# A change to a kernel

A Trainium2 kernel in Tile. Each change is traced through the code before it is run; then its result is given, and at the end why.

## The inputs

From the reference program:

~~~python
D_MODEL = 1024
BATCH = 1
SEQ = 256
DEPTH = 2
HEAD_DIM = 64
GDN_WIDTH = 3 * D_MODEL // 8
CONV_WIDTH = D_MODEL // 4
FOX_WIDTH = D_MODEL - GDN_WIDTH - CONV_WIDTH
MIX_WIDTH = GDN_WIDTH + CONV_WIDTH + FOX_WIDTH
GDN_HEADS = GDN_WIDTH // HEAD_DIM
FOX_HEADS = FOX_WIDTH // HEAD_DIM
GDN_SHORT_CONV = 4
GDN_CHUNK = 64
CONV_KERNEL = 31
FOX_BLOCK = 128
FFN_DENSE = ((8 * D_MODEL // 3 + 127) // 128) * 128
N_EXPERTS = 8
TOP_K = 2
FFN_EXPERT = 7 * D_MODEL // 2
MOE_BLOCK = 128
N_DENSE = (DEPTH + 1) // 2
N_MOE = DEPTH // 2
DEEPNORM_ALPHA = (2 * DEPTH) ** 0.25
DEEPNORM_BETA = (8 * DEPTH) ** -0.25
LN_EPS = 1e-5
NORM_EPS = 1e-6
IN_SIZES = (GDN_WIDTH, GDN_WIDTH, GDN_WIDTH, GDN_HEADS, GDN_HEADS, GDN_WIDTH,
            2 * CONV_WIDTH,
            FOX_WIDTH, FOX_WIDTH, FOX_WIDTH, FOX_HEADS)
IN_COLS = sum(IN_SIZES)
CHUNK = 64
WINDOW = 128
WIN_CHUNKS = WINDOW // CHUNK
BAND = (WIN_CHUNKS + 1) * CHUNK
ATTN_WIDTH = D_MODEL // 2
LRU_WIDTH = D_MODEL
def setup_inputs(seed=0):
    out = dict(first_inputs(seed))
    for name, value in second_inputs(seed + 1).items():
        if name != "x":
            out[name + "_2"] = value
    return out
def setup_inputs(seed=0):
    import zlib
    import numpy as np
    out = dict(_drawn_inputs(seed))
    spreads = {}
    factors = {'gdn_norm_w': 3.478,
     'cnv_dw_b': 3.565,
     'cnv_ln_g': 3.551,
     'cnv_ln_b': 7.442,
     'gate_bias_2': 3.543,
     'attn_sinks_2': 23.894,
     'lru_ba_2': 8.0,
     'lru_bx_2': 4.388,
     'mem_norm_2': 8.0,
     'conv_b_2': 2.873,
     'ffn2_norm_2': 4.315}
    for name, (base, spread) in spreads.items():
        noise = np.random.default_rng([zlib.crc32(name.encode()), seed]).standard_normal(out[name].shape)
        drawn = base * np.exp(spread * noise) if base else spread * noise
        out[name] = jnp.asarray(drawn.astype(out[name].dtype))
    for name, factor in factors.items():
        out[name] = (out[name] * factor).astype(out[name].dtype)
    return out
~~~

## The kernel

This version passes the check below. Parts that the changes do not touch are left out, as marked.

~~~python
import math
from contextlib import ExitStack
import numpy as np
import concourse.bass as bass
import concourse.tile as tile
from concourse import mybir
F32 = mybir.dt.float32
F32R = mybir.dt.float32r
BF16 = mybir.dt.bfloat16
I32 = mybir.dt.int32
AF = mybir.ActivationFunctionType
ALU = mybir.AluOpType
AX = mybir.AxisListType
PSUM = bass.MemoryType.PSUM
T = 256
D = 1024
KD = 8
FF = 2816
KF = 22
FE = 3584
NE = 8
ALPHA = 4.0 ** 0.25
CH = 2048
NEG = -1.0e30
LEVELS = (16, 32)
# ... lines 26 to 28 left out
    same = (j // 64) == (c // 64)
# ... lines 30 to 73 left out
C_OFF, C_ARR = _consts()
C_N = C_OFF["mL"][0]
C_F = (C_ARR.shape[1] - C_N) // 128
MASKS = ("mL", "mA", "mC") + tuple(f"M{b}" for b in LEVELS) + tuple(f"M_same{b}" for b in LEVELS + (64,))
def _cols(v):
    return np.ascontiguousarray(np.asarray(v).reshape(-1, 128).T)
# ... lines 80 to 88 left out
        cols[f"cdw{l}"] = g("cnv_dw_w")[l].reshape(31, 2, 128).transpose(2, 1, 0).reshape(128, 62)
        for n in ("cnv_dw_b", "cnv_ln_g", "cnv_ln_b", "ln_mix_g", "ln_mix_b", "ln_ffn_g", "ln_ffn_b"):
            cols[f"{n}{l}"] = _cols(g(n)[l])
        z6 = np.zeros(6, np.float32)
        rows[f"sbias{l}"] = np.concatenate([g("gdn_dt_bias")[l], z6, g("fox_f_bias")[l]])
        rows[f"alog{l}"] = np.concatenate([g("gdn_a_log")[l], z6, z6])
        for n in ("ffn1_norm", "mix_norm", "gate_bias", "conv_b", "lru_ba", "lru_bx", "lru_lambda",
                  "mem_norm", "ffn2_norm"):
            cols[f"{n}_2{l}"] = _cols(g(n + "_2")[l])
        cols[f"cw2{l}"] = g("conv_w_2")[l].reshape(4, 8, 128).transpose(2, 1, 0).reshape(128, 32)
        rows[f"sinks{l}"] = g("attn_sinks_2")[l]
    cols["final_norm"] = _cols(g("final_norm_2"))
    rows["sgn"] = np.concatenate([np.ones(6), -np.ones(12)]).astype(np.float32)
    return cols, rows
def _pack(d, axis):
    offs, arrs, o = {}, [], 0
    for k, v in d.items():
        n = v.shape[-1]
        offs[k] = (o, n)
        arrs.append(v)
        o += n
    return offs, np.ascontiguousarray(np.concatenate(arrs, axis))
_SHAPES = {
    'mix_scale': (2, 1024), 'gdn_conv_w': (2, 4, 1152), 'gdn_a_log': (2, 6), 'gdn_dt_bias': (2, 6),
    'gdn_norm_w': (2, 64), 'cnv_dw_w': (2, 31, 256), 'cnv_dw_b': (2, 256), 'cnv_ln_g': (2, 256),
    'cnv_ln_b': (2, 256), 'fox_f_bias': (2, 6), 'ln_mix_g': (2, 1024), 'ln_mix_b': (2, 1024),
    'ln_ffn_g': (2, 1024), 'ln_ffn_b': (2, 1024), 'ffn1_norm_2': (2, 1024), 'mix_norm_2': (2, 1024),
    'gate_bias_2': (2, 3072), 'attn_sinks_2': (2, 8), 'conv_w_2': (2, 4, 1024), 'conv_b_2': (2, 1024),
    'lru_ba_2': (2, 1024), 'lru_bx_2': (2, 1024), 'lru_lambda_2': (2, 1024), 'mem_norm_2': (2, 1024),
    'ffn2_norm_2': (2, 1024), 'final_norm_2': (1024,),
}
_z = {k: np.zeros(s, np.float32) for k, s in _SHAPES.items()}
_c, _r = _params(_z)
P_OFF, _pa = _pack(_c, 1)
R_OFF, _ra = _pack(_r, 0)
P_N, R_N = _pa.shape[1], _ra.shape[0]
SMALL = {
    'x': (128, KD, T), 'mem': (128, KD, T), 'cst': C_ARR.shape, 'pc': (128, P_N), 'pr': (1, R_N),
    'wrt': (128, KD, NE), 'lru': (2, 2, 128, 8, 64),
}
STREAM = {
    's1': 2 * D * 3218 + 2 * D * D + 3 * D * FF,
    'sm': NE * 3 * D * FE,
    's2': 2 * (D * 6400 + 512 * D + D * D + 512 * D + D * D + D * D + 6 * D * FF),
}
RAW = 4
NG2 = 12
CS = 1024
FIRST = 768
NHL = 4
NU = {'br': 32, 'm': 16, 'w': 18}
PSB = {'mm': 3, 'sm': 2, 'fx': 2, 'st': 1}
QPERM = [0, 4, 1, 5, 2, 6, 3, 7]
class K:
    def __init__(self, tc, nc, a, ctx):
        self.tc, self.nc, self.a, self.ctx = tc, nc, a, ctx
        self.log = {s: [] for s in STREAM}
        self.pos = {s: 0 for s in STREAM}
        self.cur = None
        ep = lambda **kw: ctx.enter_context(tc.tile_pool(**kw))
        self.base = ep(name="base", bufs=1)
        self.wp = ep(name="wp", bufs=1)
        self.pm = ep(name="pm", bufs=1, space=PSUM)
        self.ph = None
    def act(self, out, in_, func, bias=0.0, scale=1.0, **kw):
        if func == AF.Copy:
            return self.nc.scalar.activation(out, in_, func, scale=scale, **kw)
        return self.nc.scalar.activation(out, in_, func, bias=bias, scale=scale, **kw)
    def tt(self, out, a, b, op):
        return self.nc.vector.tensor_tensor(out=out, in0=a, in1=b, op=op)
    def ts(self, out, a, s1, op0, s2=None, op1=None):
        if op1 is None:
            return self.nc.vector.tensor_scalar(out=out, in0=a, scalar1=s1, scalar2=None, op0=op0)
        return self.nc.vector.tensor_scalar(out=out, in0=a, scalar1=s1, scalar2=s2, op0=op0, op1=op1)
    def stt(self, out, a, s, b, op0, op1):
        return self.nc.vector.scalar_tensor_tensor(out=out, in0=a, scalar=s, in1=b, op0=op0, op1=op1)
    def mm(self, out, l, r, start, stop, **kw):
        return self.nc.tensor.matmul(out, lhsT=l, rhs=r, start=start, stop=stop, skip_group_check=True, **kw)
    def mm3(self, out, lp, rp, start, stop):
        (lh, ll), (rh, rl) = lp, rp
        self.mm(out, lh, rh, start, False)
        self.mm(out, lh, rl, False, False)
        self.mm(out, ll, rh, False, stop)
    def tr(self, out, in_):
        n = in_.shape[0]
        return self.nc.tensor.transpose(out, in_, self.c("ident")[:n, :n])
    def split(self, h, l, src, scale=None):
        if scale is None:
            self.act(h, src, AF.Copy)
            self.tt(l, src, h.bitcast(F32), ALU.subtract)
        else:
            self.act(h, src, AF.Copy, scale=scale)
            self.stt(l, src, scale, h.bitcast(F32), ALU.mult, ALU.subtract)
    def c(self, n):
        o, w = C_OFF[n]
        return self.cst[:, o:o + w]
    def p(self, n, i=None):
        o, w = P_OFF[n]
        return self.pc[:, o:o + w] if i is None else self.pc[:, o + i:o + i + 1]
    def r(self, n):
        o, w = R_OFF[n]
        return self.pr[:, o:o + w]
    def setup(self):
        nc, a = self.nc, self.a
        self.pc = self.base.tile([128, P_N], F32, name="pc")
        self.pr = self.base.tile([128, R_N], F32, name="pr")
        self.cst = self.base.tile([128, C_N], F32, name="cst")
        self.wrt = self.base.tile([128, KD, NE], F32, name="wrt")
        self.ready = False
    def setup2(self):
        if self.ready:
            return
        self.ready = True
        nc, a = self.nc, self.a
        nc.scalar.dma_start(out=self.pc, in_=a['pc'])
        nc.scalar.dma_start(out=self.cst, in_=a['cst'][:, :C_N])
        nc.scalar.dma_start(out=self.pr, in_=a['pr'].to_broadcast([128, R_N]))
        f = self.base.tile([128, C_F, 128], F32, name="mk", tag="xz", bufs=2)
        nc.scalar.dma_start(out=f.rearrange("p a b -> p (a b)"), in_=a['cst'][:, C_N:])
        nc.scalar.dma_start(out=self.wrt, in_=a['wrt'])
        self.fmask = f
    def setup3(self):
        if self.ready == 2:
            return
        self.setup2()
        self.ready = 2
        nc, f = self.nc, self.fmask
        self.identb = self.base.tile([128, 128], BF16, name="identb")
        nc.vector.tensor_copy(out=self.identb, in_=self.c("ident"))
        t = self.base.tile([128, len(MASKS), 128], BF16, name="mkb")
        nc.gpsimd.tensor_copy(out=t, in_=f[:, :len(MASKS)])
        self.masks = {n: t[:, i] for i, n in enumerate(MASKS)}
        sel = self.base.tile([128, 512], F32R, name="selt")
        self.act(sel, f[:, len(MASKS):].rearrange("p a b -> p (a b)"), AF.Copy)
        self.selc = sel[:, :18]
        self.selq = sel[:, 128:].rearrange("p (i c) -> p i c", i=3)
        w = lambda n, m: self.base.tile([128, m], F32, name=n)
        self.negA, self.cdw, self.gnm = [], [], []
        self.hb = {n: [] for n in ("lru_ba", "lru_bx", "gate_bias")}
        lam, e, t = w("lam", 2 * KD), w("lspe", 2 * KD), w("lsp", 2 * KD)
        for l in range(2):
            nc.vector.tensor_copy(out=lam[:, l * KD:l * KD + KD], in_=self.p(f"lru_lambda_2{l}"))
        self.act(e, lam, AF.Abs)
        self.act(e, e, AF.Exp, scale=-1.0)
        self.act(e, e, AF.Ln, bias=self.c("one"))
        self.ts(t, lam, -1.0, ALU.mult, 0.0, ALU.max)
        self.tt(t, t, e, ALU.add)
        self.ts(t, t, -4.0, ALU.mult)
        self.lsp = [t[:, l * KD:l * KD + KD] for l in range(2)]
        for l in range(2):
            t = w(f"negA{l}", 18)
            self.act(t, self.r(f"alog{l}"), AF.Exp)
            self.negA.append(t)
            t = w(f"cdwh{l}", 62)
            self.ts(t, self.p(f"cdw{l}"), 0.5, ALU.mult)
            self.cdw.append(t)
            t = w(f"gnm{l}", 3)
            self.ts(t, self.p(f"mix_scale{l}")[:, 0:3], self.p(f"gnw{l}"), ALU.mult)
            self.gnm.append(t)
            for n in self.hb:
                t = w(f"{n}{l}", P_OFF[f"{n}_2{l}"][1])
                self.ts(t, self.p(f"{n}_2{l}"), 0.5, ALU.mult)
                self.hb[n].append(t)
    def run_pieces(self, st, pieces, pre=None):
        i = 0
        while i < len(pieces):
            n, j = 0, i
            while j < len(pieces) and n + pieces[j][4] <= (FIRST if pre and not i else CH):
                n += pieces[j][4]
                j += 1
            raw = self.load_chunk(st, pieces[i:j], n) if i or not pre else pre
            o = 0
            while i < j:
                w, m = 0, i
                while m < j and w + pieces[m][4] <= CS:
                    w += pieces[m][4]
                    m += 1
                hi = self.wp.tile([128, CS], F32R, name="hi", tag="hi", bufs=NHL)
                lo = self.wp.tile([128, CS], F32R, name="lo", tag="lo", bufs=NHL)
                self.act(hi[:, :w], raw[:, o:o + w], AF.Copy)
                self.tt(lo[:, :w], raw[:, o:o + w], hi[:, :w].bitcast(F32), ALU.subtract)
                o += w
                w = 0
                for q in pieces[i:m]:
                    yield q, (hi[:, w:w + q[4]], lo[:, w:w + q[4]])
                    w += q[4]
                i = m
    def raw(self):
        return self.wp.tile([128, CH], F32, name="raw", tag="raw", bufs=RAW)
    def load_chunk(self, st, pieces, n):
        off = self.pos[st]
        self.pos[st] += 128 * n
        self.log[st].append((tuple(pieces), off, n))
        raw = self.raw()
        src = self.a[st][off:off + 128 * n].rearrange("(p n) -> p n", p=128)
        self.nc.sync.dma_start(out=raw[:, :n], in_=src)
        return raw
    def bank(self, tag="mm", shape=(2, 256), dt=F32):
        return self.pm.tile([128] + list(shape), dt, name="ps_" + tag, tag=tag, bufs=PSB[tag])
    def sb(self, shape, name, dt=F32, bufs=1):
        return self.ph.tile([128] + list(shape), dt, name=name, tag=name, bufs=bufs)
    def projS(self, st, groups, K_, rhs, evict, korder=None, hook=None, pre=None):
        order = korder or list(range(K_))
        pieces = [(n, ix, k * 128, c0, 128) for g in groups for k in order for (n, ix, c0) in g]
        it = self.run_pieces(st, pieces, pre)
        i0 = 0
        for g in groups:
            banks = [self.bank() for _ in range((len(g) + 1) // 2)]
            for n, k in enumerate(order):
                rp = rhs(k)
                for j in range(len(g)):
                    _, lp = next(it)
                    self.mm3(banks[j // 2][:, j % 2], lp, rp, start=(n == 0 and (j % 2 == 0)), stop=(n == K_ - 1))
            if hook:
                hook()
            for j in range(0, len(g), 2):
                n = min(2, len(g) - j)
                evict(i0 + j, n, banks[j // 2][:, :n])
            i0 += len(g)
    def projM(self, st, name, idx, col0, w, K_, lhs, evict):
        pieces = [(name, idx, k * 128, col0, w) for k in range(K_)]
        it = self.run_pieces(st, pieces)
        banks = [self.bank(shape=(512,)) for _ in range(2)]
        for k in range(K_):
            lh, ll = lhs(k)
            _, rp = next(it)
            for t in range(2):
                s = slice(t * 128, t * 128 + 128)
                self.mm3(banks[t][:, :w], (lh[:, s], ll[:, s]), rp, start=(k == 0), stop=(k == K_ - 1))
        for t in range(2):
            evict(t, banks[t][:, :w])
    def stats(self, n, mean):
        st = self.bank("st", shape=(2, 2))
        keep = {}
        def mms(c, src, start, stop):
            for t in range(2):
                self.mm(st[:, t, c:c + 1], src[:, t * 128:t * 128 + 128], self.c("one"), start=start and t == 0, stop=stop)
        def add(c, z):
            last = c == n - 1
            if mean:
                if c == 0:
                    keep['z'] = z
# ... lines 331 to 333 left out
                else:
                    acc = keep.get('za')
                    if acc is None:
                        acc = keep['za'] = self.base.tile([128, T], F32, name="sz", tag="sz", bufs=1)
                    self.tt(acc, keep['z'], z, ALU.add)
                    keep['z'] = acc
            if c == 0:
                keep['q'] = self.base.tile([128, T], F32, name="sq", tag="sq", bufs=1)
# ... lines 342 to 351 left out
    def rstd(self, var, name):
        o = self.small([2], name + "_r")
        self.nc.gpsimd.tensor_tensor(out=o, in0=var, in1=self.c("mhalf"), op=ALU.pow)
        return o
    def small(self, shape, name, dt=F32, bufs=2):
        return self.base.tile([128] + list(shape), dt, name=name, tag=name, bufs=bufs)
    def ln_finish(self, st, n, eps):
# ... lines 359 to 368 left out
        for i, col in enumerate((r, mr)):
            for t in range(2):
                self.mm(b[:, i, t * 128:t * 128 + 128], col[:, t:t + 1].to_broadcast([128, 128]), self.c("ident"),
                        start=(i == 0 and t == 0), stop=True)
        return b
    def rms_finish(self, st, n=D):
        v = self.small([2], "rms_v")
        self.ts(v, st[:, :2, 1], 1.0 / n, ALU.mult, 1e-6, ALU.add)
        r = self.rstd(v, "rms")
        b = self.bank("sm", shape=(T,))
        for t in range(2):
            self.mm(b[:, t * 128:t * 128 + 128], r[:, t:t + 1].to_broadcast([128, 128]), self.c("ident"),
                    start=(t == 0), stop=True)
        R = self.small([T], "R", bufs=2)
        self.act(R, b, AF.Copy)
        return R, r
    def new_x(self, name):
        return self.base.tile([128, KD, T], F32, name=name, tag="xz", bufs=2)
    def new_hl(self):
        h = self.base.tile([128, KD, T], F32R, name="xh", tag="xh", bufs=1)
        l = self.base.tile([128, KD, T], F32R, name="xl", tag="xl", bufs=1)
        return h, l
    def tmp(self, name="tmp", shape=(T,), dt=F32):
        return self.base.tile([128] + list(shape), dt, name=name, tag="tmp", bufs=8)
    def xhl(self, k):
        return self.xh[:, k], self.xl[:, k]
    def phase(self):
        return self.tc.tile_pool(name="phase", bufs=1)
    def ffn(self, st, n1, n3, n2, idx, evict, R=None):
        h = self.ph.tile([128, KF, T], F32R, name="ffh", tag="ffh", bufs=1)
        l = self.ph.tile([128, KF, T], F32R, name="ffl", tag="ffl", bufs=1)
        def ev(i, n, ps):
            f = i // 2
            if R is not None:
                ab = self.sb([2, T], "ffab", bufs=3)
                self.tt(ab, ps, R[:, None, :].to_broadcast([128, 2, T]), ALU.mult)
            else:
                ab = ps
            s = self.tmp("ffs")
            self.act(s, ab[:, 0], AF.Silu)
            self.tt(s, s, ab[:, 1], ALU.mult)
            self.split(h[:, f], l[:, f], s)
        g0 = PSB['mm']
        fs = [list(range(g0))] + [[f] for f in range(g0, KF)]
        groups = [[(n, idx, f * 128) for f in g for n in (n1, n3)] for g in fs]
        self.projS(st, groups, KD, self.xhl, ev)
        groups = [[(n2, idx, 0), (n2, idx, 128)]] + [[(n2, idx, c * 128)] for c in range(2, KD)]
        self.projS(st, groups, KF, lambda k: (h[:, k], l[:, k]), evict)
    def resid_ln(self):
        z = self.new_x("z")
        st, add = self.stats(KD, True)
        x = self.x
        def ev(c0, n, ps):
            for i in range(n):
                c = c0 + i
                self.stt(z[:, c], x[:, c], ALPHA, ps[:, i], ALU.mult, ALU.add)
                add(c, z[:, c])
        return z, st, ev
    def ln_apply(self, z, b, gname, bname, hl=True, gain=None):
        x = self.new_x("x")
        h, l = self.new_hl() if hl else (None, None)
        st, add = self.stats(KD, False) if gain else (None, None)
        for c in range(KD):
            t1 = self.tmp()
            self.tt(t1, z[:, c], b[:, 0], ALU.mult)
            self.tt(t1, t1, b[:, 1], ALU.add)
            self.act(x[:, c], t1, AF.Identity, bias=self.p(bname, c), scale=self.p(gname, c))
            if gain:
                add(c, x[:, c])
            if hl:
                self.split(h[:, c], l[:, c], x[:, c], self.p(gain, c) if gain else None)
        self.x, self.xh, self.xl = x, h, l
        return st
    def ffn_block1(self, l):
        with self.phase() as self.ph:
            z, st, ev = self.resid_ln()
            self.ffn('s1', 'ffn_w1', 'ffn_w3', 'ffn_w2', l, ev)
            b = self.ln_finish(st, D, 1e-5)
            self.ln_apply(z, b, f"ln_ffn_g{l}", f"ln_ffn_b{l}")
    def resid_rms(self, scale, gain):
        z = self.new_x("z")
        st, add = self.stats(KD, False)
        x = self.x
        h, l = self.new_hl() if gain else (None, None)
        def ev(c0, n, ps):
            for i in range(n):
                c = c0 + i
                self.stt(z[:, c], ps[:, i], scale, x[:, c], ALU.mult, ALU.add)
                add(c, z[:, c])
                if gain:
                    self.split(h[:, c], l[:, c], z[:, c], self.p(gain, c))
        return z, st, h, l, ev
    def softmax_T(self, segs, sink=None, scale=1.0):
        ns = len(segs)
        m = self.small([2], "fmx", bufs=4)
        sm = self.small([2], "fsum", bufs=4)
        pp = self.ph.tile([128, 2, T], F32, name="fp", tag="fp", bufs=2)
        for j, (s, n) in enumerate(segs):
            self.nc.vector.tensor_reduce(out=m[:, j:j + 1], in_=s, axis=AX.X, op=ALU.max, negate=sink is None)
        if sink is not None:
            self.ts(m[:, :ns], m[:, :ns], sink, ALU.max, -1.0, ALU.mult)
        elif scale != 1.0:
            self.ts(m[:, :ns], m[:, :ns], scale, ALU.mult)
        for j, (s, n) in enumerate(segs):
            self.act(pp[:, j, :n], s, AF.Exp, bias=m[:, j:j + 1], scale=scale, accum_out=sm[:, j:j + 1])
        if sink is not None:
            es = self.small([2], "fes", bufs=4)
            self.act(es[:, :ns], m[:, :ns], AF.Exp, bias=sink)
            self.tt(sm[:, :ns], sm[:, :ns], es[:, :ns], ALU.add)
        self.nc.vector.reciprocal(sm[:, :ns], sm[:, :ns])
        pt = self.bank("fx", shape=(4, 128))
        i = 0
        for j, (s, n) in enumerate(segs):
            self.ts(pp[:, j, :n], pp[:, j, :n], sm[:, j:j + 1], ALU.mult)
            for kt in range(n // 128):
                self.tr(pt[:, i], pp[:, j, kt * 128:kt * 128 + 128])
                i += 1
        sT = self.ph.tile([128, 4, 128], F32, name="fpT", tag="fpT", bufs=3)
        self.act(sT[:, :i], pt[:, :i], AF.Copy)
        out, i = [], 0
        for s, n in segs:
            out.append(sT[:, i:i + n // 128])
            i += n // 128
        return out
    def mixer1(self, l, first=False):
        with self.phase() as self.ph:
            self._mixer1(l, first)
    def _mixer1(self, l, first):
        nc = self.nc
        x = self.x
        W = 'w_in'
        n0 = dict(q=0, k=384, v=768, gate=1164, ga=1548, gb=1804, fq=2060, fk=2444, fv=2828)
        cols = lambda n, m: [(W, l, n0[n] + i * 128) for i in range(m)]
        qkv = [self.g2("qkv") for _ in range(3)]
        fb = self.new_x("fb")
        gl, fq, fk = fb[:, 0:2], fb[:, 2:5], fb[:, 5:8]
        uu = self.sb([2, T], "uu")
        fv = self.sb([2, 384], "fv")
        G = self.sb([5, T], "G")
        def ev_qkv(i0, n, ps):
            for j in range(n):
                i = i0 + j
                if i < 2:
                    self.act(gl[:, i], ps[:, j], AF.Tanh, scale=0.5)
                    continue
                i -= 2
                acc = self.tmp("cacc")
                self.act(acc, ps[:, j], AF.Copy, scale=self.p(f"gcw{l}", i * 4 + 3))
                for s in (1, 2, 3):
                    self.stt(acc[:, s:], ps[:, j, :T - s], self.p(f"gcw{l}", i * 4 + 3 - s), acc[:, s:], ALU.mult, ALU.add)
                self.act(qkv[i // 3][:, i % 3], acc, AF.Silu)
        cl = cols('gb', 2) + cols('q', 9)
        pre = None
        if first:
            pre = self.load_chunk('s1', [(n, ix, 0, c0, 128) for (n, ix, c0) in cl[:6]], FIRST)
            self.load_rest()
            self.split_x()
        self.projS('s1', [cl[:6], cl[6:8], cl[8:10], cl[10:]], KD, self.xhl, ev_qkv, hook=self.setup2, pre=pre)
        self.setup3()
        a1 = self.small([2, 18], "a1", bufs=1)
        bc = lambda r: r[:, None, :].to_broadcast([128, 2, 18])
        def ev_v(t, ps):
            self.act(fv[:, t], ps[:, :384], AF.Copy)
            self.tt(a1[:, t], ps[:, 384:402], self.r(f"sbias{l}"), ALU.add)
        self.projM('s1', 'w_in_v', l, 0, 402, KD, self.xhl, ev_v)
        self.tt(a1, a1, bc(self.r("sgn")), ALU.mult)
        e1 = self.small([2, 18], "e1", bufs=1)
        self.act(e1, a1, AF.Abs)
        self.act(e1, e1, AF.Exp, scale=-1.0)
        self.act(e1, e1, AF.Ln, bias=self.c("one"))
        self.stt(a1, a1, 0.0, e1, ALU.max, ALU.add)
        val = self.small([2, 18], "val", bufs=1)
        self.stt(val, a1, -1.0, bc(self.negA[l]), ALU.mult, ALU.mult)
        g, lnb, logf = val[:, :, 0:6], val[:, :, 6:12], val[:, :, 12:18]
        oS = self.gdn(l, qkv, g, lnb)
        def ev_rest(i0, n, ps):
            for j in range(n):
                i = i0 + j
                if i < 2:
                    self.stt(uu[:, i], gl[:, i], 1.0, ps[:, j], ALU.add, ALU.mult)
                elif i < 5:
                    self.act(fq[:, i - 2], ps[:, j], AF.Copy, scale=0.125)
                elif i < 8:
                    self.act(fk[:, i - 5], ps[:, j], AF.Copy)
                else:
                    self.act(G[:, i - 8], ps[:, j], AF.Copy)
        cl = cols('ga', 2) + cols('fq', 3) + cols('fk', 3) + cols('gate', 3)
        self.projS('s1', [cl[i:i + 2] for i in range(0, 11, 2)], KD, self.xhl, ev_rest)
        mh, ml = self.new_hl()
        self.fox(l, fq, fk, fv, logf, mh, ml)
        self.conv_branch(l, uu, G)
        self.act(G, G, AF.Silu)
        for i in range(2):
            self.split(mh[:, 3 + i], ml[:, 3 + i], G[:, 3 + i], self.p(f"mix_scale{l}", 3 + i))
        self.gdn_out(l, oS, G, mh, ml)
        z, st, ev = self.resid_ln()
        order = [5, 6, 7, 3, 4, 0, 1, 2]
        groups = [[('w_out', l, c * 128) for c in range(0, 6)]] + [[('w_out', l, c * 128)] for c in range(6, 8)]
        self.projS('s1', groups, KD, lambda k: (mh[:, k], ml[:, k]), ev, korder=order)
        b = self.ln_finish(st, D, 1e-5)
        self.ln_apply(z, b, f"ln_mix_g{l}", f"ln_mix_b{l}")
    def g1(self, name):
        return self.ph.tile([128, 3, 128], F32, name=name, tag="g1", bufs=6)
    def g2(self, name, shape=(3, T)):
        return self.ph.tile([128] + list(shape), F32, name=name, tag="g2", bufs=NG2)
    def rows_r(self, src, ps_rows):
        n = src.shape[2]
        rx = self.ph.tile([128, 2, 128], F32, name="rx", tag="rx", bufs=1)
        self.nc.gpsimd.memset(rx, 0.0)
        hi = rx[:, :, 0:n]
        hr = self.small([2, 12], "rxh", F32R, bufs=1)
        self.act(hr[:, :, :n], src, AF.Copy)
        self.nc.vector.tensor_copy(out=hi, in_=hr[:, :, :n].bitcast(F32))
        self.tt(rx[:, :, 32:32 + n], src, hi, ALU.subtract)
        for t in range(2):
            self.tr(ps_rows[:, t], rx[:, t])
    def gdn(self, l, qkv, g, lnb):
        nc = self.nc
        q, k, v = qkv
        H = lambda i, par: 2 * i + par
        ss = self.bank("sm", shape=(2, 12))
        for i in range(6):
            sq = self.tmp("zq")
            self.act(sq, qkv[i // 3][:, i % 3], AF.Square)
            for t in range(2):
                self.mm(ss[:, t, 2 * i:2 * i + 2], sq[:, t * 128:t * 128 + 128], self.c("hsel"),
                        start=(i == 0 and t == 0), stop=True)
        lr = self.small([2, 12], "lr", bufs=1)
        self.act(lr, ss, AF.Ln, bias=self.c("eps6"))
        self.ts(lr, lr, -0.5, ALU.mult)
        gcp = self.bank("sm", shape=(2, 12))
        for t in range(2):
            self.mm(gcp[:, t, 0:6], self.c("U64"), g[:, t], start=(t == 0), stop=True)
            self.mm(gcp[:, t, 6:12], self.c("B64"), g[:, t], start=False, stop=True)
        rv = self.small([2, 12], "rv", bufs=1)
        cb, rA = rv[:, :, 0:6], rv[:, :, 6:12]
        self.tt(cb, lr[:, :, 6:12], gcp[:, :, 0:6], ALU.subtract)
        self.stt(rA, lr[:, :, 0:6], -math.log(8.0), gcp[:, :, 0:6], ALU.add, ALU.add)
        rL = self.small([2, 6], "rL", bufs=1)
        self.tt(rL, lr[:, :, 6:12], gcp[:, :, 0:6], ALU.add)
        self.tt(rL, rL, lnb, ALU.add)
        ex = self.small([2, 18], "ex", bufs=1)
        self.tt(ex[:, :, 6:12], cb, gcp[:, :, 6:12], ALU.add)
        rp = self.bank("sm", shape=(2, 128))
        self.rows_r(rv, rp)
        rows = self.ph.tile([128, T], F32R, name="rows", tag="rows", bufs=1)
        self.act(rows, rp.rearrange("p t c -> p (t c)"), AF.Copy)
        def decay(kind, mask, bias):
            out = [self.g2(f"dec{t}", (2, 3, 128)) for t in range(2)]
            for i in range(3):
                pd = self.bank("sm", shape=(2, 2, 128))
                self.mm(pd.rearrange("p a t c -> p (a t) c"), self.identb,
                        self.masks[mask][:, None, :].to_broadcast([128, 4, 128]), start=True, stop=False)
                for par in range(2):
                    hh = kind * 6 + H(i, par)
                    self.mm(pd[:, par].rearrange("p t c -> p (t c)"), self.selc[:, hh:hh + 1].to_broadcast([128, 128]),
                            rows, start=False, stop=True)
                for t in range(2):
                    for par in range(2):
                        self.act(out[t][:, par, i], pd[:, par, t], AF.Exp, bias=bias[:, t, H(i, par):H(i, par) + 1])
            return out
        def gram(dec, other):
            for t in range(2):
                s = slice(t * 128, t * 128 + 128)
                for par in range(2):
                    hp = slice(par * 64, par * 64 + 64)
                    pg = self.bank("sm", shape=(3, 128))
                    for i in range(3):
                        self.mm(pg[:, i], k[hp, i, s], other[hp, i, s], start=True, stop=True)
                    self.tt(dec[t][:, par], pg, dec[t][:, par], ALU.mult)
            return dec
        L = gram(decay(0, "mL", rL), k)
        six = lambda a: a.rearrange("p a i c -> p (a i) c")
        mk = lambda n: self.masks[n][:, None, :].to_broadcast([128, 6, 128])
        d16 = self.c("d16")[:, None, :].to_broadcast([128, 12, 16])
        At = [self.g2("A", (6, 128)) for _ in range(2)]
        dl = self.ph.tile([128, 12, 16], F32, name="dl", tag="dl", bufs=1)
        for t in range(2):
            self.tt(At[t], six(L[t]), mk("M_same16"), ALU.mult)
            nc.vector.tensor_reduce(out=dl[:, 6 * t:6 * t + 6], in_=At[t].rearrange("p m (r j) -> p m j r", j=16), axis=AX.X,
                                    op=ALU.add)
        self.tt(dl, d16, dl, ALU.subtract)
        xt = self.ph.tile([128, 12, 16], F32, name="xt16", tag="xt16", bufs=1)
        nc.vector.tensor_copy(out=xt, in_=d16)
        prod = self.ph.tile([128, 12 * 16], F32, name="xpr", tag="xpr", bufs=1)
        for i0 in range(0, 16, 2):
            dd = self.ph.tile([128, 2, 192], F32, name="dd", tag="dd", bufs=2)
            nc.gpsimd.tensor_tensor(out=dd, in0=dl.rearrange("p m j -> p (m j)")[:, None].to_broadcast([128, 2, 192]),
                                    in1=self.c("d16")[:, i0:i0 + 2, None].to_broadcast([128, 2, 192]), op=ALU.mult)
            pb = self.bank("sm", shape=(2, 12, 16))
            self.mm(pb.rearrange("p a m j -> p (a m j)"), self.c("B16"), dd.rearrange("p a n -> p (a n)"), start=True, stop=True)
# ... lines 660 to 666 left out
        X = [self.g2("X", (6, 128)) for _ in range(2)]
        XT = [self.g2("XT", (6, 128)) for _ in range(2)]
        def expand(t, n, b):
            r = 128 // b
            self.tt(XT[t].rearrange("p m (r j) -> p m r j", r=r), n[:, :, None, :].to_broadcast([128, 6, r, b]),
                    self.masks[f"M_same{b}"].rearrange("p (r j) -> p r j", r=r)[:, None].to_broadcast([128, 6, r, b]),
                    ALU.mult)
        for b in LEVELS:
            for t in range(2):
                A = At[t]
                nc.gpsimd.tensor_tensor(out=A, in0=six(L[t]), in1=mk(f"M{b}"), op=ALU.mult)
                if b == 16:
                    expand(t, xc[t], b)
# ... lines 680 to 692 left out
                n = self.ph.tile([128, 6, 2 * b], F32, name="xc", tag=f"xc{b}", bufs=2)
# ... lines 694 to 702 left out
        vb = self.g2("vb", (2, 6, 64))
        b64 = lambda s: s[:, :, None].to_broadcast([128, 6, 64])
        for t in range(2):
            pt = self.bank("sm", shape=(3, 128))
# ... lines 707 to 724 left out
        for i in range(3):
            for t in range(2):
                for par in range(2):
                    self.mm(pe[par * 64:par * 64 + 64, i, 2 * t:2 * t + 2],
                            g[:, t, H(i, par):H(i, par) + 1].to_broadcast([128, 64]), self.c("hsel"),
                            start=(i == 0 and t == 0), stop=True)
        eg = self.small([3, 4], "eg", bufs=1)
# ... lines 732 to 748 left out
        S = [None]
# ... lines 750 to 786 left out
    def gdn_out(self, l, oS, G, mh, ml):
        v = self.g2("gv")
        for i in range(3):
            sq = self.tmp("zq")
            self.act(sq, oS[:, i], AF.Square)
            pr = self.bank("sm", shape=(T,))
            self.mm(pr, self.c("B64"), sq, start=True, stop=True)
            self.ts(v[:, i], pr, 1.0 / 64, ALU.mult, 1e-6, ALU.add)
        self.act(v, v, AF.Sqrt)
        self.nc.vector.reciprocal(v, v)
# ... lines 797 to 818 left out
    def fox(self, l, fq, fk, fv, logf, mh, ml):
        pc = self.bank("fx", shape=(2, 6))
        self.mm(pc[:, 0], self.c("triU"), logf[:, 0], start=True, stop=True)
        self.mm(pc[:, 1], self.c("one").to_broadcast([128, 128]), logf[:, 0], start=False, stop=False)
        self.mm(pc[:, 1], self.c("triU"), logf[:, 1], start=False, stop=True)
        cc = self.small([2, 6], "fcc", bufs=1)
        self.act(cc, pc, AF.Copy)
        pr = self.bank("fx", shape=(2, 128))
        self.rows_r(cc, pr)
        cr = self.ph.tile([128, T], F32R, name="cr", tag="cr", bufs=1)
        self.act(cr, pr.rearrange("p t c -> p (t c)"), AF.Copy)
        for i in range(3):
            PT = []
            for par in range(2):
# ... lines 833 to 836 left out
                for t, a, n in ((0, 0, 128), (1, 256, 256)):
                    qt = slice(t * 128, t * 128 + 128)
                    self.mm(ps[:, a:a + T], self.selc[:, 12 + h:13 + h].to_broadcast([128, 128]), cr, start=(t == 0),
                            stop=False)
                    self.mm(ps[:, a:a + T], cr[:, qt], self.selc[:, h:h + 1].to_broadcast([128, T]), start=False,
                            stop=False)
                    self.mm(ps[:, a + n - 128:a + n], self.identb, self.masks["mC"], start=False, stop=False)
# ... lines 844 to 854 left out
    def moe(self, l):
        with self.phase() as self.ph:
            return self._moe(l)
    def _top1(self, lg, name):
        m = self.small([2], name + "m")
        self.nc.vector.tensor_reduce(out=m, in_=lg, axis=AX.X, op=ALU.max)
        bc = lambda z: z[:, :, None].to_broadcast([128, 2, NE])
        i8 = self.c("iota8")[:, None, :].to_broadcast([128, 2, NE])
        cand = self.small([2, NE], name + "c")
        self.tt(cand, lg, bc(m), ALU.is_equal)
# ... lines 865 to 870 left out
    def _moe(self, l):
# ... lines 872 to 874 left out
        for t in range(2):
            for k in range(KD):
                self.mm(lgp[:, t], x[:, k, t * 128:t * 128 + 128], self.wrt[:, k], start=(k == 0 and t == 0),
                        stop=(k == KD - 1))
        lg = self.small([2, NE], "lg")
# ... lines 880 to 890 left out
        self.tt(ge, ge, gr, ALU.mult)
        bc = lambda z: z[:, :, None].to_broadcast([128, 2, NE])
        gate = self.small([2, NE], "gatee")
        self.tt(gate, o1, bc(gr), ALU.mult)
# ... lines 895 to 900 left out
        self.mm(rp[:, 0], self.c("triS"), sel[:, 0], start=True, stop=True)
        self.mm(rp[:, 1], self.c("one").to_broadcast([128, 128]), sel[:, 0], start=False, stop=False)
        self.mm(rp[:, 1], self.c("triS"), sel[:, 1], start=False, stop=True)
        self.mm(rp[:, 2], self.c("one").to_broadcast([128, 128]), sel[:, 0], start=False, stop=False)
        self.mm(rp[:, 2], self.c("one").to_broadcast([128, 128]), sel[:, 1], start=False, stop=True)
        rank = self.small([2, NE], "rank")
        self.stt(rank, rp[:, 0:2], 1.0, sel, ALU.add, ALU.mult)
# ... lines 908 to 912 left out
        xth = self.base.tile([128, 2, KD, 128], F32R, name="xth", tag="xh", bufs=1)
        xtl = self.base.tile([128, 2, KD, 128], F32R, name="xtl", tag="xl", bufs=1)
# ... lines 915 to 939 left out
    def _experts(self, xth, xtl, rank, gate, acc, tile_):
        nc = self.nc
        NB = FE // 512
# ... lines 943 to 947 left out
        def prep(e0):
            oh = self.ph.tile([128, 2, 2, 128], F32R, name="oh", tag="oh", bufs=2)
# ... lines 950 to 952 left out
            h = self.ph.tile([128, KD, 2, 128], F32R, name="xgh", tag="xgh", bufs=2)
            lo = self.ph.tile([128, KD, 2, 128], F32R, name="xgl", tag="xgl", bufs=2)
# ... lines 955 to 962 left out
            oht = self.ph.tile([128, 2, 2, 128], F32R, name="oht", tag="oht", bufs=2)
# ... lines 964 to 977 left out
        def up(e, fb):
# ... lines 979 to 986 left out
            s = self.ph.tile([128, 4, 128], F32, name="es", tag="es", bufs=2)
# ... lines 988 to 991 left out
        def down(e, fb, s):
# ... lines 993 to 995 left out
            hh = self.ph.tile([128, 4, 128], F32R, name="hh", tag="hh", bufs=2)
            hl = self.ph.tile([128, 4, 128], F32R, name="hl", tag="hl", bufs=2)
            self.split(hh, hl, pt)
            if fb == 0:
                st['y'] = [self.pm.tile([128, 512], F32, name=f"py{i}", tag="fx", bufs=PSB["fx"]) for i in range(2)]
# ... lines 1001 to 1007 left out
            if fb == NB - 1:
                oht, gs = xg[e][2:]
                yh = self.ph.tile([128, KD, 128], F32R, name="yh", tag="yh", bufs=1)
                yl = self.ph.tile([128, KD, 128], F32R, name="yl", tag="yl", bufs=1)
# ... lines 1012 to 1032 left out
    def u(self, tag, name, dt=F32, shape=(T,)):
        return self.ph.tile([128] + list(shape), dt, name=name, tag=tag, bufs=NU[tag])
    def ffn_block2(self, n, l, st, gain):
        with self.phase() as self.ph:
            R, _ = self.rms_finish(st)
# ... lines 1038 to 1040 left out
            def evict(c0, n_, ps):
                if not box:
                    box['r'] = self.resid_rms(0.5, gain)
                box['r'][4](c0, n_, ps)
# ... lines 1045 to 1048 left out
    def mem_kv(self, l):
        mt = self.raw().rearrange("p (k t) -> p k t", k=KD)
        self.nc.sync.dma_start(out=mt, in_=self.a['mem'])
        st, add = self.stats(KD, False)
# ... lines 1053 to 1059 left out
        W = 'w_mem_kv_2'
        km = [self.u("w", "km") for _ in range(4)]
        vm = [[self.u("w", "vm") for _ in range(2)] for _ in range(2)]
        def ev_k(i0, n, ps):
            for j in range(n):
                self.tt(km[i0 + j], ps[:, j], R, ALU.mult)
        def ev_v(t, ps):
            for i in range(2):
                self.act(vm[t][i], ps[:, i * T:i * T + T], AF.Copy, scale=r[:, t:t + 1])
        pr = lambda k: (mh[k], ml[k])
        self.projS('s2', [[(W, l, i * 128) for i in range(4)]], KD, pr, ev_k)
        self.projM('s2', W, l, 512, 512, KD, pr, ev_v)
        return km, vm
    def mixer2(self, l, st):
        with self.phase() as self.ph:
            return self._mixer2(l, st)
    def _mixer2(self, l, st):
        nc = self.nc
        W = 'w_in_2'
        R, r = self.rms_finish(st)
        Rb = lambda n: R[:, None, :].to_broadcast([128, n, T])
        o = dict(q=0, k=512, v=640, xr=768, yr=1792, cq=2816, g=3328)
        cols = lambda n, m: [(W, l, o[n] + i * 128) for i in range(m)]
        xr = self.new_x("xr")
        def lru_in(i0, n, ps):
            for j in range(n):
                i = i0 + j
                raw = self.tmp("xraw")
                self.tt(raw, ps[:, j], R, ALU.mult)
                self.act(xr[:, i], raw, AF.Identity, scale=self.p(f"cw2{l}", i * 4 + 3), bias=self.p(f"conv_b_2{l}", i))
                for s in (1, 2, 3):
                    self.stt(xr[:, i, s:], raw[:, :T - s], self.p(f"cw2{l}", i * 4 + 3 - s), xr[:, i, s:],
                             ALU.mult, ALU.add)
        cl = cols('xr', KD)
        self.projS('s2', [cl[:6], cl[6:]], KD, self.xhl, lru_in)
        lw = self.lru_load(l)
        A2 = self.raw().rearrange("p (k t) -> p k t", k=KD)
        aa = [self.u("w", "aa") for _ in range(KD)]
        gi = []
# ... lines 1099 to 1120 left out
        def ev_y(i0, n, ps):
            self.tt(yr[:, i0:i0 + n], ps, Rb(n), ALU.mult)
# ... lines 1123 to 1132 left out
        def ev_q(i0, n, ps):
            for j in range(n):
                i = i0 + j
                if i < 4:
                    self.stt(qs[i], ps[:, j], 0.125, R, ALU.mult, ALU.mult)
                else:
                    self.tt(kT, ps[:, j], R, ALU.mult)
# ... lines 1140 to 1145 left out
        for i in range(4):
            PT = []
            for kv in range(2):
# ... lines 1149 to 1152 left out
                ss = self.ph.tile([128, 384], F32, name="ss", tag="ss", bufs=2)
# ... lines 1154 to 1166 left out
        def ev_c(i0, n, ps):
            for j in range(n):
                self.tt(cq[i0 + j], ps[:, j], R, ALU.mult)
# ... lines 1170 to 1173 left out
        for i in range(4):
# ... lines 1175 to 1177 left out
            PT = self.softmax_T([(ps[:, t], T) for t in range(2)], scale=128.0 ** -0.5)
# ... lines 1179 to 1185 left out
        def ev_g(c):
            def ev(i, n, ps):
                gg = self.u("w", "gg")
                self.tt(gg, ps[:, 0], R, ALU.mult)
                self.act(gg, gg, AF.Tanh, scale=0.5, bias=self.hb["gate_bias"][l][:, i * KD + c:i * KD + c + 1])
                gates[c, i] = gg
            return ev
# ... lines 1193 to 1200 left out
                def ev(i, n_, ps):
                    self.stt(g, g, 1.0, ps[:, 0], ALU.add, ALU.mult)
# ... lines 1203 to 1208 left out
        NG = 5
# ... lines 1210 to 1220 left out
    def load_x(self, ap):
        x = self.x = self.new_x("x")
        self.nc.sync.dma_start(out=x[:, :2], in_=ap[:, :2])
    def load_rest(self):
        self.nc.sync.dma_start(out=self.x[:, 2:], in_=self.a['x'][:, 2:])
    def split_x(self, gain=None):
        self.xh, self.xl = self.new_hl()
        for c in range(KD):
            self.split(self.xh[:, c], self.xl[:, c], self.x[:, c], self.p(gain, c) if gain else None)
    def x_stats(self):
        st, add = self.stats(KD, False)
        for c in range(KD):
            add(c, self.x[:, c])
        return st
    def final(self, st, out):
        R, _ = self.rms_finish(st)
        y = self.new_x("y")
        for c in range(KD):
            self.stt(y[:, c], self.x[:, c], self.p("final_norm", c), R, ALU.mult, ALU.mult)
            self.nc.sync.dma_start(out=out[:, c], in_=y[:, c])
# ... lines 1241 to 1254 left out
    def run(self, out):
        self.load_x(self.a['x'])
        self.setup()
        self.mixer1(0, True)
        self.ffn_block1(0)
        self.mixer1(1)
        st = self.moe(1)
        for l in range(2):
            st = self.ffn_block2('ffn1', l, st, f"mix_norm_2{l}")
            st = self.mixer2(l, st)
            st = self.ffn_block2('ffn2', l, st, "ffn1_norm_21" if l == 0 else None)
        self.final(st, out)
# ... lines 1267 to 1282 left out
def _stream(inp, log, size):
    out = np.empty((size,), np.float32)
    cache = {}
    for pieces, off, n in log:
        dst = out[off:off + 128 * n].reshape(128, n)
        o = 0
        for name, idx, row, col, w in pieces:
            if (name, idx) not in cache:
                cache[name, idx] = _weight(inp, name, idx)
            dst[:, o:o + w] = cache[name, idx][row:row + 128, col:col + w]
            o += w
    return out
def _smalls(inp):
    g = lambda n: np.asarray(inp[n])
    tl = lambda m: np.ascontiguousarray(m.T.reshape(KD, 128, T).transpose(1, 0, 2))
    cols, rows = _params(inp)
    lru = np.stack([g('lru_wa_2'), g('lru_wx_2')], 1)
    return {
        'x': tl(g('x')[0]), 'mem': tl(g('mem_2')[0]), 'cst': C_ARR, 'pc': _pack(cols, 1)[1],
        'pr': _pack(rows, 0)[1][None, :],
        'wrt': np.ascontiguousarray(g('moe_router')[0].reshape(KD, 128, NE).transpose(1, 0, 2)),
        'lru': np.ascontiguousarray(lru.reshape(2, 2, 8, 2, 64, 64).transpose(0, 1, 3, 4, 2, 5)).reshape(2, 2, 128, 8, 64),
    }
def _build(nc, tc_cls, main):
    a = {}
    for n, s in SMALL.items():
        a[n] = nc.dram_tensor("in_" + n, list(s), F32, kind="ExternalInput").ap()
    for n, s in STREAM.items():
        a[n] = nc.dram_tensor("in_" + n, [s], F32, kind="ExternalInput").ap()
    out = nc.dram_tensor("out_0", [128, KD, T], F32, kind="ExternalOutput").ap()
    with tc_cls(nc) as tc:
        with ExitStack() as ctx:
            k = K(tc, nc, a, ctx)
            main(k, out)
    return k
def kernel(**inputs):
    import concourse.bacc as _bacc
    import concourse.tile as _tile
    from concourse.bass_utils import run_bass_kernel_spmd as _run
    nc = _bacc.Bacc("TRN2", target_bir_lowering=False, num_devices=1)
    k = _build(nc, _tile.TileContext, lambda k, out: k.run(out))
    arrays = {"in_" + n: v for n, v in _smalls(inputs).items()}
    for n, s in STREAM.items():
        arrays["in_" + n] = _stream(inputs, k.log[n], s)
    r = _run(nc, [arrays], core_ids=[0])
    y = r.results[0]["out_0"]
    return np.ascontiguousarray(y.transpose(2, 1, 0).reshape(T, D))[None]
~~~

## The check

Each version is built for the chip and then run in the instruction-level simulator with its race detector on. The run must end, and the outputs must be finite and agree with the reference within bounds. A version can fail by a data race, a semaphore race, a deadlock, NaN or inf, wrong values, a read of memory that it has not written, or a refusal by the build. The simulator fills memory that was never written with NaN and refuses most reads of bytes that still belong to an earlier tile. Tile gives a tile its slot at its first write; tiles of one tag take their slots in the order in which the code first writes them, while other ready work may be reordered; a deadlock over slots is found when the kernel is built.

## Change 1, to the kernel above

~~~diff
--- before.py
+++ after.py
@@ -201,18 +201,17 @@
         self.ready = True
         nc, a = self.nc, self.a
         nc.scalar.dma_start(out=self.pc, in_=a['pc'])
-        nc.scalar.dma_start(out=self.cst, in_=a['cst'][:, :C_N])
-        nc.scalar.dma_start(out=self.pr, in_=a['pr'].to_broadcast([128, R_N]))
-        f = self.base.tile([128, C_F, 128], F32, name="mk", tag="xz", bufs=2)
-        nc.scalar.dma_start(out=f.rearrange("p a b -> p (a b)"), in_=a['cst'][:, C_N:])
-        nc.scalar.dma_start(out=self.wrt, in_=a['wrt'])
-        self.fmask = f
     def setup3(self):
         if self.ready == 2:
             return
         self.setup2()
         self.ready = 2
-        nc, f = self.nc, self.fmask
+        nc, a = self.nc, self.a
+        nc.scalar.dma_start(out=self.cst, in_=a['cst'][:, :C_N])
+        nc.scalar.dma_start(out=self.pr, in_=a['pr'].to_broadcast([128, R_N]))
+        f = self.raw()[:, :C_F * 128].rearrange("p (a b) -> p a b", b=128)
+        nc.scalar.dma_start(out=f.rearrange("p a b -> p (a b)"), in_=a['cst'][:, C_N:])
+        nc.scalar.dma_start(out=self.wrt, in_=a['wrt'])
         self.identb = self.base.tile([128, 128], BF16, name="identb")
         nc.vector.tensor_copy(out=self.identb, in_=self.c("ident"))
         t = self.base.tile([128, len(MASKS), 128], BF16, name="mkb")
@@ -524,12 +523,12 @@
             self.load_rest()
             self.split_x()
         self.projS('s1', [cl[:6], cl[6:8], cl[8:10], cl[10:]], KD, self.xhl, ev_qkv, hook=self.setup2, pre=pre)
-        self.setup3()
         a1 = self.small([2, 18], "a1", bufs=1)
         bc = lambda r: r[:, None, :].to_broadcast([128, 2, 18])
         def ev_v(t, ps):
             self.act(fv[:, t], ps[:, :384], AF.Copy)
             self.tt(a1[:, t], ps[:, 384:402], self.r(f"sbias{l}"), ALU.add)
+        self.setup3()
         self.projM('s1', 'w_in_v', l, 0, 402, KD, self.xhl, ev_v)
         self.tt(a1, a1, bc(self.r("sgn")), ALU.mult)
         e1 = self.small([2, 18], "e1", bufs=1)
~~~

### Trace

1. The diff, hunk by hunk.
 - `setup2` keeps only the `pc` DMA. The loads of `cst`, `pr`, the mask block `mk` (tag `xz`, bufs=2) and `wrt`, and the name `self.fmask`, go.
 - `setup3` now issues those four DMAs on the scalar queue. `f` becomes a view of `self.raw()`: tag `raw`, pool `wp`, 4 slots of 2048 fp32.
 - In `_mixer1` the call `self.setup3()` moves below the definition of `ev_v`, still before `projM`.

2. Does anything read `cst`, `pr` or `wrt` before `setup3` writes them? Work traced before that call is `load_x`, `setup` (which only names tiles), `load_chunk`, `load_rest`, `split_x()` and the first `projS`. `split_x` has `gain=None`, so neither `self.p` nor `self.c` is called. `projS` runs `mm3`, which uses the weight pieces and `xhl`. `ev_qkv` reads `self.p(f"gcw{l}", ...)`, which is `pc`. No printed line among these touches `cst` or `pr`.

3. Is `pc` still written before its first read? In `projS`, `if hook: hook()` stands before the `evict` loop. In group 0, `setup2` therefore writes `pc` before the first eviction. Later hooks find `self.ready` True and return, and `setup3` calls `setup2`, which returns too. In `mixer1(1)`, `self.ready == 2` is truthy for both. Each load is issued once.

4. The definition of `ev_v` reads `self.r(f"sbias{l}")` only when called, inside `projM`, after `setup3` has traced the `pr` DMA. Within `setup3`, the four DMAs precede `tensor_copy(out=self.identb, in_=self.c("ident"))`, the gpsimd mask copy, `self.act(sel, ...)`, the `Ln` with `self.c("one")` and the `alog` read. `wrt` is first read in `_moe`. Tile derives the waits from these tracked accesses.

5. Shapes of the view. `MASKS` has 3 + 2 + 3 = 8 names, and `sel` is 512 wide, so `f[:, 8:]` must hold 4 blocks. Hence `C_F` = 12 and `C_F * 128` = 1536, within the 2048 columns of a raw slot. The view is [128, 12, 128]. Merging it back gives [128, 1536], contiguous per partition, with row pitch 2048, and partitions come from dim 0 only. The source `cst[:, C_N:]` has 1536 columns, as the passing DMA required. The readers touch blocks 0..7 and 8..11, all written; columns 1536..2047 are never read. Raw is SBUF, so the gpsimd read is legal.

6. Slots of `raw`. First `projS`: (6+2+2+3)·8 = 104 pieces, 13312 columns. The first chunk is 768 columns; the remaining 12544 make six chunks of 2048 and one of 256, so eight chunks, 0..7. Chunks load lazily in `run_pieces`, and `projS` consumes all 104 pieces, so `f` is the ninth raw tile and takes the slot after chunk 4. The chunks of `projM` follow it.

7. Could `f` and its neighbours wait in a ring? Chunk 4 is freed by its hi activation and lo subtract, both traced before `f`. Those need hi/lo slots, freed by matmuls of the same `projS`, whose banks `ev_qkv` evicts. That path needs only `pc` and `qkv` slots, nothing from `setup3`. `f` itself is freed by the mask copy and `sel`, whose outputs go to base tiles of their own. The next chunk in that slot waits for those two reads. Even with the DMA sitting on the in-order ACT queue, its predecessors precede it, so the chain is acyclic.

8. Could a later user still read `f` after the slot is reused? `self.masks` slices `t`; `selc` and `selq` slice `sel`. `self.fmask` appears in no printed line after the edit. Reuse by the sync-queue chunk DMA is a tracked write after read across queues. The Trainium skill's DMA page says the issuing queue does not order DMAs; the completion semaphores that Tile generates do.

9. Tag `xz` without `mk`: the order is now `x`, `fb`, then `z`. `fb` takes the second slot directly. `z` is first written in the `w_out` eviction, after the readers of `gl`, `fq` and `fk`; `fox` and `conv_branch` are partly unseen, but they are called before `resid_ln`. The xz slot size stays 8 KiB, set by `x`, and no pool gains a slot.

10. Weighing: the riskiest new access is the mask DMA into a rotating weight slot. It is closed by the copy into `t` and the activation into `sel`, which are the only readers and precede the slot's release. Nothing printed yields a fault; the forecast is a pass.

Verdict before the run: it passes the check (chance of passing: 94 in 100).

### Result

The version passed the check.

## Why change 1 passed

A near version deadlocked:

~~~text
DeadlockException: Deadlock detected!
Tile mk_491 (needed by I-492, InstDMACopy from kernel.py::213) is waiting for a slot of tag 'xz' of pool 'base' (bufs=2); all of that tag's slots are held by fb_76, x_64.
Tile hi_1926 (needed by I-1928, InstActivation from kernel.py::155) is waiting for a slot of tag 'hi' (without tag= or offset=, a tile's tag is its name) of pool 'wp' (bufs=4); all of that tag's slots are held by hi_1810, hi_1838, hi_1868, hi_1896.
[cut]
~~~

From that version to this one:

~~~diff
--- before.py
+++ after.py
@@ -210,5 +210,5 @@
         nc.scalar.dma_start(out=self.cst, in_=a['cst'][:, :C_N])
         nc.scalar.dma_start(out=self.pr, in_=a['pr'].to_broadcast([128, R_N]))
-        f = self.base.tile([128, C_F, 128], F32, name="mk", tag="xz", bufs=2)
+        f = self.raw()[:, :C_F * 128].rearrange("p (a b) -> p a b", b=128)
         nc.scalar.dma_start(out=f.rearrange("p a b -> p (a b)"), in_=a['cst'][:, C_N:])
         nc.scalar.dma_start(out=self.wrt, in_=a['wrt'])
~~~

The riskiest point is where the mask block lives once its DMA moves behind the first `projS`. Tag `xz` has two slots. `x` holds one until the residual in `resid_ln` reads it. `gl` is `fb[:, 0:2]`, and `ev_qkv` first writes it in group 0, so `fb` holds the other until `ev_rest` has read `gl` and `fox` has read `fq` and `fk`.

The near version still asked `xz` for `mk` in `setup3`. The message says so: `mk_491` waits for a slot of `xz`, "held by fb_76, x_64". The masks and selectors copied from `mk` are needed by `gdn` and `fox` before those holders can retire, so the wait is a cycle. The full `hi` ring is likely a consequence; the cut message does not show the whole chain.

This version takes `f = self.raw()[:, :C_F * 128]...`. Its slot was last used by an earlier weight chunk, which ends at its hi activation and lo subtract, neither needing the masks. `f` ends at the copies into `t` and `sel`.

In the kernel before the change, `hook()` ran before `evict`, so `mk` was first written ahead of `fb`, and `fb` only waited for mask copies that need nothing from `fb`. The rule comes from the message and Tile's slot-at-first-write behaviour.

On a chip. No chip run of this version is shown, and a pass in the simulator leaves that open.

The trace in hindsight. Steps 6 and 7 decided it: the view sits in the `raw` ring, and its predecessor retires without the masks. The count in step 6 is false: `cl` has 2 + 9 = 11 entries and `cl[10:]` holds one, so there are (6+2+2+1)·8 = 88 pieces and 11264 columns. That makes one chunk of 768, five of 2048 and one of 256, so `f` is the eighth raw tile, after chunk 3 and not chunk 4 as steps 6 and 7 say. Chunk 3 is a weight chunk of the same `projS`, so the argument holds for it too.

Step 7 is false in "needs only `pc` and `qkv` slots": `ev_qkv` also writes `gl`, part of `fb` on tag `xz`, and `acc` on tag `tmp`. Step 9 gives `fb` its free slot, so the conclusion stands.

`C_F` = 12 in step 5 is inferred from the 512-wide `sel`, since `_consts` is left out. Step 9 leans on the partly unseen `fox`; `conv_branch` is left out altogether, but it is passed `uu` and `G` and no part of `fb`. The pass settles the doubts on build and slots.

To carry over. When a load is moved later, list which tiles of its tag are first written before the new place, and check that their last readers do not depend on the data being loaded.
